# A change to a kernel

A Trainium2 kernel in raw Bass. Each change is traced through the code before it is run; then its result is given, and at the end why.

## The inputs

From the reference program:

~~~python
D_MODEL = 1024
BATCH = 1
SEQ = 1024
DEPTH = 1
DEC_BATCH = 8
DEC_SEQ = 8
PAST_LEN = 256
PAGE_SIZE = 128
POOL_WIDTH = D_MODEL // 4
SGU_WIDTH = D_MODEL // 4
ATT_WIDTH = D_MODEL // 2
MIX_WIDTH = POOL_WIDTH + SGU_WIDTH + ATT_WIDTH
POOL_WINDOWS = (2, 4, 8, 16)
POOL_GROUPS = len(POOL_WINDOWS)
POOL_GROUP_DIM = POOL_WIDTH // POOL_GROUPS
POOL_WMAX = max(POOL_WINDOWS)
POOL_BUF = POOL_WMAX - 1
SGU_GROUPS = 4
SGU_GROUP_DIM = SGU_WIDTH // SGU_GROUPS
SGU_CHUNK = 128
N_HEADS = 8
HEAD_DIM = ATT_WIDTH // N_HEADS
N_KV = 2
REP = N_HEADS // N_KV
N_BRANCH = 3
CMP_BLOCK = 32
CMP_HIDDEN = 2 * HEAD_DIM
SEL_BLOCK = 64
CMP_PER_SEL = SEL_BLOCK // CMP_BLOCK
N_SEL = 16
WINDOW = 512
Q_BLOCK = 128
FORCED_SCORE = 1e4
IN_WIDTH = POOL_WIDTH + 2 * SGU_WIDTH + ATT_WIDTH + N_BRANCH * 2 * N_KV * HEAD_DIM + N_HEADS * N_BRANCH
N_BUCKETS = 32
REL_MAX_DIST = 128
N_EXPERTS = 16
N_GROUPS = 4
EXPERTS_PER_GROUP = N_EXPERTS // N_GROUPS
TOP_K = 2
D_EXPERT = 512
LN_EPS = 1e-5
~~~

The reference program's inputs, by name, type and shape:

~~~text
x_prompt: float32 [1, 1024, 1024]
x_sample: float32 [8, 8, 1024]
cache_cmp_kv: float32 [1, 20, 128, 2, 2, 64]
cache_sel_kv: float32 [1, 20, 128, 2, 2, 64]
state_win_kv: float32 [1, 8, 256, 2, 2, 64]
state_pool: float32 [1, 8, 15, 256]
page_table: int32 [8, 2]
c_prompt: float32 [1, 1024]
c_sample: float32 [8, 1024]
w_in: float32 [1, 1024, 2072]
w_out: float32 [1, 1024, 1024]
pool_w: float32 [1, 4, 64, 64]
pool_scale: float32 [1, 256]
sgu_ln_g: float32 [1, 256]
sgu_ln_b: float32 [1, 256]
sgu_w: float32 [1, 4, 128, 128]
sgu_b: float32 [1, 4, 128]
cmp_pe: float32 [1, 2, 32, 64]
cmp_w1: float32 [1, 2, 2048, 128]
cmp_w2: float32 [1, 2, 128, 64]
rel_bias: float32 [32, 8]
w_mod: float32 [1, 1024, 6144]
b_mod: float32 [1, 6144]
ln_g: float32 [1, 2, 1024]
ln_b: float32 [1, 2, 1024]
router_w: float32 [1024, 16]
router_b: float32 [16]
moe_w_gate: float32 [1, 16, 1024, 512]
moe_w_up: float32 [1, 16, 1024, 512]
moe_w_down: float32 [1, 16, 512, 1024]
~~~

## The kernel

This version passes the check below. Parts that the changes do not touch are left out, as marked.

~~~python
import math
from contextlib import ExitStack
import numpy as np
import concourse.bass as bass
from concourse import mybir
F32, F32R, BF16, I32 = mybir.dt.float32, mybir.dt.float32r, mybir.dt.bfloat16, mybir.dt.int32
ALU, ACT, AX = mybir.AluOpType, mybir.ActivationFunctionType, mybir.AxisListType
P = 128
D = 1024
KT = D // P
SEQ, NB, JS = 1024, 8, 8
NS = NB * JS
NP_TILES = SEQ // P
NT = NP_TILES + 1
# ... lines 15 to 20 left out
HD, NKV, REP, NH = 64, 2, 4, 8
# ... lines 22 to 31 left out
MQ = 256
# ... lines 33 to 56 left out
def tile_rows(i):
    return P if i < NP_TILES else NS
# ... lines 59 to 137 left out
    c.high, = allocate(c, 0, ("high", END_ - L_, F32))
def memory_output(c):
    c.wo_parts, c.mix_parts, c.high = allocate(
        c, 1, ("wo_parts", 2 * KT * D, F32R), ("mix_parts", 4 * D, F32R), ("high_2", 6 * D + P, F32))
# ... lines 142 to 150 left out
def setup(nc, ctx, t):
# ... lines 152 to 155 left out
    c.sem = lambda name: ctx.enter_context(nc.semaphore(name))
# ... lines 157 to 179 left out
    c.page = ctx.enter_context(nc.sbuf_tensor("page", [1, NB * NPAGE], I32))
# ... lines 181 to 210 left out
    c.x_in, c.out_done, c.cph_in, c.page_in = c.sem("x_in"), c.sem("out_done"), c.sem("cph_in"), c.sem("page_in")
# ... lines 212 to 230 left out
def mod_load(c, sp, n):
# ... lines 232 to 234 left out
    src = c.t["w_mod"][0].rearrange("(k p) n -> p k n", p=P)[:, 4 * hh:4 * hh + 4, v * D:(v + 1) * D]
    sp.dma_start(c.modw[mod_place(n)], src).then_inc(c.modw_in[mod_place(n)], 16)
# ... lines 237 to 249 left out
    dve.wait_ge(c.mod_half_done, 2 * v + 2)
    if v == 0:
        dve.wait_ge(c.modb_in, 16 * 4)
    one = 0.0 if v in (0, 3) else 1.0
    m = c.modb[:, v, :]
    ins = dve.scalar_tensor_tensor(out=m, in0=c.bank(4 + v % 2)[:, 0:MQ], scalar=one, in1=m, op0=ALU.add, op1=ALU.add)
    if v == 4:
        ins.then_inc(c.fold_step, 1)
        dve.wait_ge(c.fold_step, 1)
        dve.wait_ge(c.ln1_in, 16 * 8)
        shift, scale, offset = c.modb[:, 3, :], c.ln1_g, c.ln1_b
        dve.tensor_tensor(offset, offset, m, ALU.mult).then_inc(c.fold_step, 1)
        dve.wait_ge(c.fold_step, 2)
        dve.tensor_tensor(shift, shift, offset, ALU.add)
        ins = dve.tensor_tensor(m, m, scale, ALU.mult)
    ins.then_inc(c.mods_ready, 1)
def mod_bias_load(c, pool):
    for q in range(4):
        src = bass.AP(tensor=c.t["b_mod"].tensor, offset=MQ * q, ap=[[0, 32], [D, 6], [1, MQ]])
        pool.dma_start(c.modb[32 * q:32 * q + 32, :, :], src).then_inc(c.modb_in, 16)
def first_norm_load(c, pool):
    for dst, name in ((c.ln1_g, "ln_g"), (c.ln1_b, "ln_b")):
        if name == "ln_b":
            pool.wait_ge(c.modT_read, 1)
        for q in range(4):
            src = bass.AP(tensor=c.t[name].tensor, offset=MQ * q, ap=[[0, 32], [1, MQ]])
            pool.dma_start(dst[32 * q:32 * q + 32, :], src).then_inc(c.ln1_in, 16)
def mod_store(c, pool, v):
    pool.wait_ge(c.mods_ready, max(v + 1, 5) if v == 3 else v + 1)
    for q in range(4):
        pool.dma_start(c.mod_d[:, v * D + MQ * q:v * D + MQ * q + MQ], c.modb[32 * q:32 * q + 9, v, :]).then_inc(c.mods_out, 16)
W_CHUNKS = ((0, 512), (512, 256), (KV0, 512), (KV0 + 512, 280), (Q0, 512))
def block_projection(c):
    nc, t, sem = c.nc, c.t, c.early_sem
    c_n = c.view(XH_ + 2 * D, D)
    onehot = c.view(MIX_, TABW)
    relb = c.view(MIX_ + TABW, NH)
    tab = c.view(MIX_ + TABW + NH, TABW)
    sgu_n = c.view(KVR_, 4, P)
    sgb_n = c.view(KVR_ + 512, P)
    c.cph1 = c.view(CPH_, 2304)
    trilT, blk64 = c.cph1[:, 1536:1664], c.cph1[:, 1664 + 512:1664 + 512 + 64]
    rep8 = c.cph1[:, 1664 + 576:1664 + 640]
    c_in, ident_in, tab_in, sgu_in, cph1_in, small_in = (sem(n) for n in (
        "c_in", "ident_in", "tab_in", "sgu_in", "cph1_in", "small_in"))
    silu_done, cT_zero, cT_ps, cT_done = sem("silu_done"), sem("cT_zero"), sem("cT_ps"), sem("cT_done")
    tab_ps, tab_done, c.tab_out, neg_set = sem("tab_ps"), sem("tab_done"), sem("tab_out"), sem("neg_set")
    sgu_ps, sgu_done, sguS_ps, modT_ps, modT_done, sguS_done = (sem(n) for n in (
        "sgu_ps", "sgu_done", "sguS_ps", "modT_ps", "modT_done", "sguS_done"))
    x = c.view(XH_, D)
    hT = [c.view(XH_ + D * (1 + s), KT, P) for s in range(2)]
    zp = [c.view(ZR_ + PW * s, PW) for s in range(3)]
    zuv = [c.view(ZR_ + 3 * PW + 2 * PW * s, 2, PW) for s in range(2)]
    kv = [c.view(KVR_ + 3 * KVW * s, 3, 2, P) for s in range(2)]
    dT = c.view(ZR_ + 3840, 4, P)
    first, same, prev = (c.cph1[:, 512 * n:512 * n + 512].rearrange("p (g t) -> p g t", g=4) for n in range(3))
    pb_new = c.cph1[:, 1664 + 256:1664 + 512].rearrange("p (g t) -> p g t", g=4)
    pb_buf = c.cph1[:, 1664:1664 + 256].rearrange("p (g t) -> p g t", g=4)
    stats, mv, rstd = c.st[:, 0:6], c.st[:, 8:10], c.st[:, 12:13]
    (xT_ready, h_act, h_dve, z_ready, z_act, z_dve, q_done, q_evac, kT_ready, kT_evac, pd_ready, pd_evac, po_ready,
     po_evac, sg_ready, sgo_ready, so_ready, so_evac, vn_ready, st_ready, sqrt_done, v_copied, sg_tmp,
     link) = (sem(n) for n in (
         "xT_ready", "h_act", "h_dve", "z_ready", "z_act", "z_dve", "q_done", "q_evac", "kT_ready", "kT_evac",
         "pd_ready", "pd_evac", "po_ready", "po_evac", "sg_ready", "sgo_ready", "so_ready", "so_evac", "vn_ready",
         "st_ready", "sqrt_done", "v_copied", "sg_tmp", "vn_link"))
    kv_out = [sem(f"kv_out{s}") for s in range(2)]
    p_out, sgv_out, rows_out = sem("p_out"), sem("sgv_out"), sem("rows_out")
    c.bias_in = c.sem("bias_in")
    smp = NP_TILES
    n_kv_out = [0, 0]
    with nc.Block() as block:
        @block.sync
        def _(sp):
            sp.dma_start(c_n[0:1, :], t["c_prompt"]).then_inc(c_in, 16)
            sp.dma_start(c_n[1:9, :], t["c_sample"]).then_inc(c_in, 16)
            sp.dma_start(c.ident, t["ident"]).then_inc(ident_in, 16)
            for n in range(4):
                mod_load(c, sp, n)
            sp.dma_start(x, t["x_prompt"][0, 0:P, :]).then_inc(c.x_in, 16)
            w_src = t["w_in"][0].rearrange("(k p) n -> p k n", p=P)
# ... lines 330 to 335 stand in the diff
            sp.dma_start(relb[0:NBUCK, :], t["rel_bias"]).then_inc(tab_in, 16)
            sp.dma_start(sgu_n, t["sgu_w"][0].rearrange("g i j -> i g j")).then_inc(sgu_in, 16)
# ... lines 338 to 343 stand in the diff
                (c.pool_sc, bass.AP(tensor=t["pool_scale"].tensor, offset=0, ap=[[1, P], [P, 2]])),
                (c.lnv_g, bass.AP(tensor=t["sgu_ln_g"].tensor, offset=0, ap=[[0, P], [1, PW]])),
                (c.lnv_b, bass.AP(tensor=t["sgu_ln_b"].tensor, offset=0, ap=[[0, P], [1, PW]])),
                (c.pbuf[0:NB * PBUF, :], t["state_pool"][0].rearrange("b r w -> (b r) w")),
                (c.page[0:1, :], t["page_table"].rearrange("(a b) q -> a (b q)", a=1)),
# ... lines 349 to 363 stand in the diff
            mod_load(c, sp, 5)
            load_x(2)
            for i in range(3, 6):
                load_x(i)
                mod_load(c, sp, 2 * i)
                mod_load(c, sp, 2 * i + 1)
            load_x(6)
            sp.wait_ge(c.mod_half_done, 12)
            sp.wait_ge(c.tab_out, 16)
            for a in range(4):
                load_bias(a)
            load_x(7)
            for a in range(4, 8):
                load_bias(a)
            load_x(8)
            sp.wait_ge(z_act, 3 * NT)
            for b in range(NB):
                rows = slice(JS * b, JS * b + JS)
                sp.dma_start(t["o_win_s"][0, b, PAST - JS:PAST].rearrange("s a g d -> s (a g d)"),
                             kv[smp % 2][rows, 2, :, :].rearrange("p a d -> p (a d)")).then_inc(rows_out, 16)
                sp.dma_start(t["o_pool_s"][0, b, PBUF - JS:PBUF, :], zp[smp % 3][rows, :]).then_inc(rows_out, 16)
            sp.wait_ge(rows_out, 32 * NB)
        @block.gpsimd
        def _(pool):
            mod_bias_load(c, pool)
            c.modT_read = modT_ps
            first_norm_load(c, pool)
            for i in range(NT):
                T, s = tile_rows(i), i % 2
                if i == 4:
                    pool.dma_start(t["o_pool_s"][0, :, 0:PBUF - JS, :], t["state_pool"][0, :, JS:PBUF, :]).then_inc(c.out_done, 16)
                    pool.dma_start(t["o_win_s"][0, :, 0:PAST - JS].rearrange("b s a g d -> b (s a g d)"),
                                   t["state_win_kv"][0, :, JS:PAST].rearrange("b s a g d -> b (s a g d)")).then_inc(c.out_done, 16)
                    c.out_total += 32
                pool.wait_ge(z_act, 3 * i + 3)
                for br in range(2):
                    cp = pool.tensor_copy(c.vs[0:T, i, br, :, :].rearrange("p g d -> p (g d)"), kv[s][0:T, 1 + br, 1, :])
                cp.then_inc(v_copied, 1)
                if i < smp:
                    outs = [("o_cmp_p", 0), ("o_sel_p", 1)] + ([("o_win_p", 2)] if i >= 4 else [])
                    for name, br in outs:
                        r0 = (i - 4 if br == 2 else i) * P
                        dst = t[name][0, 0, r0:r0 + P].rearrange("s a g d -> s (a g d)")
                        pool.dma_start(dst, kv[s][:, br, :, :].rearrange("p a d -> p (a d)")).then_inc(kv_out[s], 16)
                        n_kv_out[s] += 1
                else:
                    for name, br in (("o_cmp_s", 0), ("o_sel_s", 1)):
                        pool.dma_start(t[name][0].rearrange("b s a g d -> (b s) (a g d)"),
                                       kv[s][0:NS, br, :, :].rearrange("p a d -> p (a d)")).then_inc(kv_out[s], 16)
                        n_kv_out[s] += 1
                if i == smp - 1:
                    pool.dma_start(t["o_pool_p"][0, 0], zp[i % 3][P - PBUF:P, :]).then_inc(p_out, 16)
                if i == smp:
                    pool.wait_ge(vn_ready, NT)
                    pool.dma_start(t["o_sgu_s"][0].rearrange("b j w -> (b j) w"), c.vn[i % 2][0:NS, :]).then_inc(sgv_out, 16)
                for v in {1: (2,), 3: (3, 4), 4: (5,)}.get(i, ()):
                    mod_store(c, pool, v)
            pool.wait_ge(p_out, 16)
            pool.wait_ge(sgv_out, 16)
            pool.wait_ge(c.mods_out, 64 * 4)
            for s in range(2):
                pool.wait_ge(kv_out[s], 16 * n_kv_out[s])
        kv_dmas = {}
        total = [0, 0]
        for i in range(NT):
            total[i % 2] += (2 if i < 4 else 3) if i < smp else 2
            kv_dmas[i] = 16 * total[i % 2]
        @block.tensor
        def _(pe):
            def silu_turn():
                pe.wait_ge(ident_in, 16)
                pe.wait_ge(silu_done, 1)
                for k in range(KT):
                    mm = pe.transpose(c.bank(7)[:, 9 * k:9 * k + 9], c_n[0:9, k * P:(k + 1) * P], c.ident[0:9, 0:9])
                mm.then_inc(cT_ps, 1)
                pe.wait_ge(cT_done, 1)
            def modulation_turn(v):
                pe.wait_ge(c.mods_ready, v + 1)
                for m in range(2):
                    at = (2 * v + m) * P
# ... lines 444 to 466 left out
            def transposes(i):
                T = tile_rows(i)
                pe.wait_ge(c.x_in, 16 * (i + 1))
                if i >= 1:
                    pe.wait_ge(h_act, i)
                    pe.wait_ge(h_dve, i)
                for k in range(KT):
                    mm = pe.transpose(c.bank(k // 4)[:, (k % 4) * P:(k % 4) * P + T], x[0:T, k * P:(k + 1) * P],
                                      c.ident[0:T, 0:T])
                mm.then_inc(xT_ready, 1)
            def chunk(i, n):
                T = tile_rows(i)
# ... lines 479 to 481 left out
                if n == 0:
                    if i < smp:
# ... lines 484 to 487 left out
                if n == 2:
                    pe.wait_ge(z_act, 3 * i + 1)
                if n == 3:
                    pe.wait_ge(z_dve, i + 1)
                for k in range(KT):
                    mm = pe.matmul(c.bank(2 + n % 2)[0:T, 0:w], hT[i % 2][:, k, 0:T], c.w_in[:, k, a:a + w],
                                   start=(k == 0), stop=(k == KT - 1))
                mm.then_inc(z_ready, 1)
            def queries(i):
                T = tile_rows(i)
                if i == 0:
                    pe.wait_ge(c.w_in_in[4], 16)
                    pe.wait_ge(tab_done, 1)
                    pe.wait_ge(sgu_done, 2)
                else:
                    pe.wait_ge(q_evac, i)
                for j in range(REP):
                    for k in range(KT):
                        for g in range(NKV):
                            at = Q0 + HD * (REP * g + j)
                            mm = pe.matmul(c.bank(6)[HD * g:HD * g + HD, j * P:j * P + T], c.w_in[:, k, at:at + HD],
                                           hT[i % 2][:, k, 0:T], start=(k == 0), stop=(k == KT - 1))
                mm.then_inc(q_done, 1)
            def keys(i):
                T = tile_rows(i)
                pe.wait_ge(z_act, 3 * i + 3)
                if i >= 1:
                    pe.wait_ge(so_evac, i)
                else:
                    pe.wait_ge(sguS_done, 2)
                for br in range(2):
                    mm = pe.transpose(c.bank(7)[:, br * P:br * P + T], kv[i % 2][0:T, 1 + br, 0, :], c.ident[0:T, 0:T])
                mm.then_inc(kT_ready, 1)
            def pool_window(i):
                T = tile_rows(i)
                pe.wait_ge(kT_evac, i + 1)
                if i == 0:
                    pe.wait_ge(cph1_in, 16)
                    pe.wait_ge(small_in, 16 * 6)
                for g in range(4):
                    out = c.bank(7)[0:HD, g * P:g * P + T]
                    cols = slice(g * HD, (g + 1) * HD)
                    if i == 0:
                        mm = pe.matmul(out, zp[0][:, cols], first[:, g, :], start=True, stop=True)
                    elif i < smp:
                        pe.matmul(out, zp[(i - 1) % 3][:, cols], prev[:, g, :], start=True, stop=False)
                        mm = pe.matmul(out, zp[i % 3][:, cols], same[:, g, :], start=False, stop=True)
                    else:
                        n = NB * PBUF
                        pe.matmul(out, c.pbuf[0:n, cols], pb_buf[0:n, g, :], start=True, stop=False)
                        mm = pe.matmul(out, zp[i % 3][0:NS, cols], pb_new[0:NS, g, :], start=False, stop=True)
                mm.then_inc(pd_ready, 1)
            def pool_mix(i):
                T = tile_rows(i)
                pe.wait_ge(pd_evac, i + 1)
                for g in range(4):
                    lo = HD * (g % 2)
                    mm = pe.matmul(c.bank(7)[lo:lo + HD, (g // 2) * P:(g // 2) * P + T], c.pool_w[0:HD, g, :],
                                   dT[0:HD, g, 0:T], start=True, stop=True)
                mm.then_inc(po_ready, 1)
            def gating(i):
                T = tile_rows(i)
                pe.wait_ge(po_evac, i + 1)
                pe.wait_ge(vn_ready, i + 1)
                w = c.sgu_wT if i < smp else c.sgu_wS
                for g in range(4):
                    mm = pe.matmul(c.bank(7)[0:T, g * HD:(g + 1) * HD], w[0:T, g, 0:T],
                                   c.vn[i % 2][0:T, g * HD:(g + 1) * HD], start=True, stop=True)
                mm.then_inc(sg_ready, 1)
            def gating_out(i):
                T = tile_rows(i)
                pe.wait_ge(sgo_ready, i + 1)
                for m in range(2):
                    mm = pe.transpose(c.bank(7)[:, m * P:m * P + T], c.sgo[0:T, m * P:(m + 1) * P], c.ident[0:T, 0:T])
                mm.then_inc(so_ready, 1)
            silu_turn()
            for n in range(4):
                mod_products(c, pe, n)
            for v in range(2):
                modulation_turn(v)
# ... lines 568 to 574 stand in the diff
                if i >= 1:
                    keys(last)
                if i < NT:
                    chunk(i, 1)
                if i == 0:
# ... lines 580 to 585 stand in the diff
                    chunk(i, 2)
                if i >= 1:
                    pool_mix(last)
                    if i <= 4:
                        mod_products(c, pe, 2 * i + 2)
                        mod_products(c, pe, 2 * i + 3)
                    gating(last)
                if i < NT:
                    chunk(i, 3)
                if i >= 1:
                    gating_out(last)
                if i < NT:
                    queries(i)
        @block.scalar
        def _(act):
            def h_part(i):
                act.wait_ge(xT_ready, i + 1)
                if i >= 2:
                    act.wait_ge(q_done, i - 1)
                for k in range(4):
                    a = act.activation(hT[i % 2][:, k, :], c.bank(0)[:, k * P:(k + 1) * P], ACT.Identity,
                                       bias=c.modT[:, k, 0:1], scale=c.modT[:, KT + k, 0:1])
                a.then_inc(h_act, 1)
            act.wait_ge(c_in, 32)
            act.activation(c_n[0:9, :], c_n[0:9, :], ACT.Silu).then_inc(silu_done, 1)
            act.wait_ge(modT_done, 2)
# ... lines 612 to 618 stand in the diff
                    act.wait_ge(pd_ready, i - 1)
# ... lines 620 to 625 stand in the diff
                if i >= 2:
                    act.wait_ge(kv_out[s], kv_dmas[i - 2])
                    act.wait_ge(v_copied, i - 1)
                    act.wait_ge(kT_ready, i - 1)
                act.copy(kv[s][0:T, 0:2, :, :].rearrange("p b a d -> p (b a d)"), c.bank(2)[0:T, :]).then_inc(z_act, 1)
                act.wait_ge(z_ready, 4 * i + 4)
                act.copy(kv[s][0:T, 2, :, :].rearrange("p a d -> p (a d)"), c.bank(3)[0:T, 0:KVW])
                act.copy(c.gates[0:T, i, :], c.bank(3)[0:T, KVW:KVW + 24]).then_inc(z_act, 1)
                act.wait_ge(st_ready, i + 1)
                act.activation(rstd[0:T, :], mv[0:T, 1:2], ACT.Sqrt).then_inc(sqrt_done, 1)
        @block.vector
        def _(dve):
            links = [0]
            def linked(ins):
                links[0] += 1
                ins.then_inc(link, 1)
                dve.wait_ge(link, links[0])
            def h_part(i):
                dve.wait_ge(xT_ready, i + 1)
                if i >= 2:
                    dve.wait_ge(q_done, i - 1)
                if i < smp:
                    for k in range(4, KT):
                        a = dve.tensor_scalar(hT[i % 2][:, k, :], c.bank(1)[:, (k - 4) * P:(k - 3) * P],
                                              c.modT[:, KT + k, 0:1], c.modT[:, k, 0:1], ALU.mult, ALU.add)
                    a.then_inc(h_dve, 1)
                    return
                for k in range(KT):
                    src = c.bank(k // 4)[:, (k % 4) * P:(k % 4) * P + NS].rearrange("p (b j) -> p b j", b=NB)
                    dst = hT[i % 2][:, k, 0:NS].rearrange("p (b j) -> p b j", b=NB)
                    scale = c.modT[:, KT + k, 1:9].unsqueeze(2).to_broadcast([P, NB, JS])
                    shift = c.modT[:, k, 1:9].unsqueeze(2).to_broadcast([P, NB, JS])
                    linked(dve.tensor_tensor(dst, src, scale, ALU.mult))
                    a = dve.tensor_tensor(dst, dst, shift, ALU.add)
                a.then_inc(h_dve, 1)
            def table_and_gate_weights():
                dve.wait_ge(tab_ps, 1)
                dve.wait_ge(sgu_ps, 1)
                w = TABW // 3
                for n, b in enumerate((4, 5, 6)):
                    a = dve.tensor_copy(tab[0:NH, n * w:(n + 1) * w], c.bank(b)[0:NH, 0:w])
                a.then_inc(tab_done, 1)
                dve.wait_ge(cph1_in, 16)
                dve.tensor_tensor(c.sgu_wT, c.bank(7).rearrange("p (g i) -> p g i", g=4),
                                  trilT.unsqueeze(1).to_broadcast([P, 4, P]), ALU.mult).then_inc(sgu_done, 1)
                dve.tensor_copy(c.sgu_b, c.bank(6)[:, 400:404]).then_inc(sgu_done, 1)
                dve.wait_ge(sguS_ps, 1)
                dve.tensor_tensor(c.sgu_wS[0:NS, :, :], c.bank(7)[0:NS, 0:256].rearrange("p (g i) -> p g i", g=4),
                                  blk64[0:NS, :].unsqueeze(1).to_broadcast([NS, 4, NS]), ALU.mult).then_inc(sguS_done, 1)
                dve.tensor_copy(c.sgu_bS[0:NS, :], c.bank(7)[0:NS, 256:260]).then_inc(sguS_done, 1)
            dve.memset(relb[NBUCK:NBUCK + 1, :], NEG).then_inc(neg_set, 1)
            dve.memset(c.cT, 0.0).then_inc(cT_zero, 1)
            dve.wait_ge(cT_zero, 1)
            dve.wait_ge(cT_ps, 1)
            dve.tensor_copy(c.cT[:, :, 0:9], c.bank(7, 72).rearrange("p (k a) -> p k a", k=KT)).then_inc(cT_done, 1)
            for v in range(2):
                mod_vector(c, dve, v)
                dve.wait_ge(modT_ps, v + 1)
                src = c.bank(6)[:, 256 * v:256 * v + 256].rearrange("p (m q r) -> p q m r", m=2, q=4)[:, :, :, 0:9]
                dst = c.modT[:, KT * v:KT * v + KT, :].rearrange("p (q m) r -> p q m r", m=2)
                dve.tensor_copy(dst, src).then_inc(modT_done, 1)
            dve.wait_ge(modT_done, 2)
# ... lines 688 to 697 stand in the diff
                    dve.tensor_copy(c.kT[:, :, last * P:last * P + T],
                                    c.bank(7, 256).rearrange("p (b t) -> p b t", b=2)[:, :, 0:T]).then_inc(kT_evac, 1)
                if i < NT:
                    Ti = tile_rows(i)
                    dve.wait_ge(z_ready, 4 * i + 2)
                    dve.tensor_copy(zuv[i % 2][0:Ti, 1, :], c.bank(3)[0:Ti, 0:PW]).then_inc(z_dve, 1)
                if i >= 1:
                    dve.wait_ge(pd_ready, i)
                    if i >= 2:
                        dve.wait_ge(po_ready, i - 1)
                    dve.tensor_copy(dT[0:HD, :, 0:T], c.bank(7)[0:HD, :].rearrange("p (g t) -> p g t", g=4)[:, :, 0:T])\
                        .then_inc(pd_evac, 1)
                    dve.wait_ge(po_ready, i)
                    if i == 1:
                        dve.wait_ge(c.tab_out, 16)
                    for m in range(2):
                        a = dve.tensor_scalar(c.mix[:, m, last * P:last * P + T], c.bank(7)[:, m * P:m * P + T],
                                              c.pool_sc[:, m:m + 1], None, ALU.mult)
                    a.then_inc(po_evac, 1)
                    if i <= 4:
                        mod_vector(c, dve, i + 1)
                    bias = c.sgu_b if last < smp else c.sgu_bS
                    dve.wait_ge(sg_ready, i)
                    if i >= 2:
                        dve.wait_ge(so_ready, i - 1)
                    linked(dve.tensor_tensor(c.sgo[0:T, :].rearrange("p (g d) -> p g d", g=4),
                                             c.bank(7)[0:T, 0:PW].rearrange("p (g d) -> p g d", g=4),
                                             bias[0:T, :].unsqueeze(2).to_broadcast([T, 4, HD]), ALU.add))
                    dve.tensor_tensor(c.sgo[0:T, :], c.sgo[0:T, :], zuv[last % 2][0:T, 0, :], ALU.mult).then_inc(sgo_ready, 1)
                    dve.wait_ge(so_ready, i)
                    dve.tensor_copy(c.mix[:, 2:4, last * P:last * P + T],
                                    c.bank(7, 256).rearrange("p (m t) -> p m t", m=2)[:, :, 0:T]).then_inc(so_evac, 1)
                if i < NT:
                    v, vn = zuv[i % 2][0:Ti, 1, :], c.vn[i % 2][0:Ti, :]
                    dve.wait_ge(z_dve, i + 1)
                    linked(dve.bn_stats(stats[0:Ti, :], v))
                    linked(dve.bn_aggr(mv[0:Ti, :], stats[0:Ti, :]))
                    dve.tensor_scalar(mv[0:Ti, 1:2], mv[0:Ti, 1:2], EPS, None, ALU.add).then_inc(st_ready, 1)
                    dve.wait_ge(sqrt_done, i + 1)
                    linked(dve.reciprocal(rstd[0:Ti, :], rstd[0:Ti, :]))
                    linked(dve.tensor_scalar(vn, v, mv[0:Ti, 0:1], rstd[0:Ti, :], ALU.subtract, ALU.mult))
                    linked(dve.tensor_tensor(vn, vn, c.lnv_g[0:Ti, :], ALU.mult))
                    dve.tensor_tensor(vn, vn, c.lnv_b[0:Ti, :], ALU.add).then_inc(vn_ready, 1)
                    dve.wait_ge(q_done, i + 1)
                    dve.tensor_scalar(c.qT[:, :, i * P:i * P + Ti],
                                      c.bank(6).rearrange("p (j t) -> p j t", j=4)[:, :, 0:Ti], SCALE, None, ALU.mult)\
                        .then_inc(q_evac, 1)
C2_ = KVR_ + 5120
def block_compression(c):
    nc, t, sem = c.nc, c.t, c.early_sem
    NPAIR = (SEQ + NB * PAST) // 2
    nblk = NC_P + NC_S * NB
    xcT = c.view(W_, 2, CB // 2, 2 * nblk)
    w1 = c.view(W_ + 4 * NPAIR, 2, CB // 2, P)
    o = W_ + 4 * NPAIR + 2 * (CB // 2) * P
    NAT = 8
    nat = [c.view(KVR_ + 1024 + 512 * s, 2, 4, HD) for s in range(NAT)]
    pairs = [c.view(KVR_ + 512 * s, 4, 2, HD) for s in range(2)]
    w2 = c.view(o, 2, HD)
    pe_n = c.view(o + P, P)
    peT = c.view(o + 2 * P, 2, CB // 2)
    hid = c.view(o + 2 * P + 32, 2, 2, NC_P + NC_S * NB)
    assert o + 2 * P + 32 + 384 <= MIX_
    c.kcS = c.view(C2_, nblk)
    c.kc_bd = c.view(C2_ + 96, 2, NC_P)
    c.vc2 = c.view(C2_ + 160, 2, P)
    c.vcS = c.view(C2_ + 416, 2, HD)
    cw_in, pe_in = sem("cw_in"), sem("pe_in")
    nat_in = [sem(f"nat_in{s}") for s in range(NAT)]
    paired = sem("paired")
    nt_ps, nt_ev, pe_ps, pe_ev, hid_ps, hid_ev, kc_ps, kc_ev, zeroed = (sem(n) for n in (
        "nt_ps", "nt_ev", "pe_ps", "pe_ev", "hid_ps", "hid_ev", "kc_ps", "kc_ev", "zeroed"))
    c.gate_done = c.sem("gate_done")
    tiles = NPAIR // P
    n_dma = [0] * NAT
    need = []
    for n in range(tiles):
        n_dma[n % NAT] += 1 if n < 4 else 2
        need.append(16 * n_dma[n % NAT])
    with nc.Block() as block:
        @block.sync
        def _(sp):
            sp.dma_start(pe_n[0:32, :], t["cmp_pe"][0].rearrange("s (c q) d -> (s c) (q d)", q=2)).then_inc(pe_in, 16)
            for n in range(tiles):
                if n >= NAT:
                    sp.wait_ge(paired, n - NAT + 1)
                dst = nat[n % NAT].rearrange("p q a d -> p (q a d)")
                if n < 4:
                    src = t["o_cmp_p"][0, 0, n * 256:(n + 1) * 256].rearrange("(p q) s g d -> p (q s g d)", q=2)
                    sp.dma_start(dst, src).then_inc(nat_in[n % NAT], 16)
                else:
                    b = n - 4
                    for pg in range(NPAGE):
                        at = b * NPAGE + pg
                        page = sp.value_load(c.page[0:1, at:at + 1], min_val=0, max_val=t["cache_cmp_kv"].shape[1] - 1)
                        src = t["cache_cmp_kv"][0, bass.ds(page, 1)].rearrange("n (p q) s g d -> p (n q s g d)", q=2)
                        sp.dma_start(dst[64 * pg:64 * pg + 64, :], src).then_inc(nat_in[n % NAT], 16)
            sp.dma_start(c.view(CPH_, 1072), t["cph2"]).then_inc(c.cph_in, 16)
            sp.dma_start(c.view(CPH_ + 1072, P), t["cph3"]).then_inc(c.cph_in, 16)
        @block.tensor
        def _(pe):
            pe.wait_ge(pe_in, 16)
            pe.transpose(c.bank(7)[:, 0:32], pe_n[0:32, :], c.ident[0:32, 0:32]).then_inc(pe_ps, 1)
            for n in range(tiles):
                pe.wait_ge(paired, n + 1)
                if n >= 2:
                    pe.wait_ge(nt_ev, n - 1)
                for sg in range(4):
                    mm = pe.transpose(c.bank(n % 2)[:, sg * P:(sg + 1) * P],
                                      pairs[n % 2][:, sg, :, :].rearrange("p q d -> p (q d)"), c.ident)
                mm.then_inc(nt_ps, 1)
            pe.wait_ge(nt_ev, tiles)
            pe.wait_ge(cw_in, 32)
            for s in range(2):
                for k in range(CB // 2):
                    mm = pe.matmul(c.bank(2 + s)[:, 0:2 * nblk], w1[:, s, k, :], xcT[:, s, k, :],
                                   start=(k == 0), stop=(k == CB // 2 - 1))
                mm.then_inc(hid_ps, 1)
            pe.wait_ge(hid_ev, 1)
            for g in range(2):
                mm = pe.matmul(c.bank(6)[HD * g:HD * g + HD, 0:nblk], w2[:, 0, :], hid[:, 0, g, :], start=True, stop=True)
            pe.wait_ge(hid_ev, 2)
            for x in range(4):
                pe.matmul(c.bank(4)[32 * x:32 * x + 32, 0:HD], hid[:, 1, x % 2, 0:NC_P], w2[:, 1, :], start=True, stop=True)
# ... lines 822 to 872 left out
def block_prompt_attention(c):
# ... lines 874 to 993 left out
    with nc.Block() as block:
        @block.sync
        def _(sp):
# ... lines 997 to 1008 left out
            for g in range(NKV):
                src = rows[512 + 256 * g:768 + 256 * g].rearrange("(j d) n -> d j n", d=HD)
                sp.dma_start(c.w_out[HD * g:HD * g + HD, 4:8, :], src).then_inc(c.w_out_in, 16)
# ... lines 1012 to 1216 left out
        def _(act):
# ... lines 1218 to 1231 left out
            def turned(n):
                if n >= 2:
                    values_done(act, n - 2)
                for g in range(2):
                    what = ("pair", n, g, 0)
                    act.wait_ge(t_ps, number[what] + 1)
                    dst, src = pT[n % 2][:, g, :, :].rearrange("p k q -> p (k q)"), turn_bank(what)
                    if order[n][0] == "prompt":
                        w = min(4, blocks(n)) * P
                        act.copy(dst[:, 0:w], src[:, 0:w]).then_inc(r_act, 1)
                        continue
                    w = (blocks(n) - 1) * P
                    if w:
                        act.copy(dst[:, 0:w], src[:, 0:w])
                    act.copy(dst[0:NS, w:w + P], src[0:NS, w:w + P]).then_inc(r_act, 1)
# ... lines 1247 to 1278 left out
        def _(dve):
# ... lines 1280 to 1355 left out
            def sample_bias(g):
                what = ("s_bias", g)
                dve.wait_ge(t_ps, number[what] + 1)
                src = turn_bank(what)
                for half in range(2):
                    dve.tensor_copy(bS[:, g, half, 0:PAST], src[:, 0:PAST])
                    for dst, at in ((bS[:, g, half, PAST:], PAST), (bC[:, g, half, :], 272)):
                        dst = dst.rearrange("p (b j) -> p b j", b=NB)
                        rows = src[:, at:at + JS].unsqueeze(1).to_broadcast([P, NB, JS])
# ... lines 1365 to 1387 left out
            def sample_gather(u):
# ... lines 1389 to 1395 left out
                for g in range(2):
                    src = turn_bank(what)[:, HD * g:HD * g + HD]
                    if br == 2:
                        a = dve.tensor_scalar(acc[:, g, half, :], src, cf_d[:, g:g + 1], None, ALU.mult)
                    else:
                        a = dve.scalar_tensor_tensor(out=acc[:, g, half, :], in0=src, scalar=cf_d[:, g:g + 1],
# ... lines 1402 to 1411 left out
            def sample_out():
                what = ("s_out",)
                dve.wait_ge(t_ps, number[what] + 1)
                for g in range(2):
                    for r in range(REP):
                        lo = HD * g
                        src = turn_bank(what)[lo:lo + HD, 256 * g:256 * g + 256].rearrange("p (b r j) -> p b r j", b=NB, r=REP)[:, :, r, :]
                        a = dve.tensor_copy(c.mix[lo:lo + HD, 4 + r, SEQ:].rearrange("p (b j) -> p b j", b=NB), src)
# ... lines 1420 to 1470 left out
def block_output(c):
# ... lines 1472 to 1492 left out
    smp = NP_TILES
    with nc.Block() as block:
        @block.sync
        def _(sp):
            sp.dma_start(rw, t["router_w"].rearrange("(k p) e -> p k e", p=P)).then_inc(r_in, 16)
            sp.dma_start(c.rb, row_broadcast(t["router_b"], 0, NE)).then_inc(r_in, 16)
            def load_x(i):
                T = tile_rows(i)
                src = t["x_prompt"][0, i * P:(i + 1) * P, :] if i < smp else t["x_sample"].rearrange("b j d -> (b j) d")
                sp.dma_start(x1[i % 2][0:T, :], src).then_inc(x_in6[i], 16)
            sp.dma_start(g1, row_broadcast(c.mod_d, 2 * D, D)).then_inc(g1_in, 16)
            load_x(0)
# ... lines 1505 to 1508 left out
            load_x(1)
            for v, dst in ((2, g1s), (4, scale2s), (3, shift2s)):
                sp.dma_start(dst[0:NS, :], sample_rows(c, v)).then_inc(vec2_in, 16)
            for i in range(NT):
                T = tile_rows(i)
# ... lines 1514 to 1517 left out
                if i + 2 < NT:
                    sp.wait_ge(x1_out, 16 * (i + 1))
                    load_x(i + 2)
# ... lines 1521 to 1523 left out
        def _(pe):
            def project(i, first):
                T = tile_rows(i)
# ... lines 1527 to 1540 left out
            def turn(i):
                T = tile_rows(i)
# ... lines 1543 to 1548 left out
            def route(i):
                T = tile_rows(i)
# ... lines 1551 to 1568 left out
        def _(act):
            def high_parts(i):
                T = tile_rows(i)
# ... lines 1572 to 1574 left out
            def turned(i):
                T = tile_rows(i)
# ... lines 1577 to 1582 left out
            def variance(i):
                T = tile_rows(i)
# ... lines 1585 to 1603 left out
        def _(dve):
# ... lines 1605 to 1611 left out
            def residual(i):
                T = tile_rows(i)
                if i == smp:
# ... lines 1615 to 1617 left out
                dve.tensor_tensor(t0[0:T, :], c.psum[0:T, b:b + D], (g1 if i < smp else g1s)[0:T, :], ALU.mult).then_inc(o_ev, 1)
# ... lines 1619 to 1624 left out
            def normed(i):
                T = tile_rows(i)
# ... lines 1627 to 1634 left out
                linked(dve.scalar_tensor_tensor(out=out, in0=t0[0:T, :], scalar=less[0:T, :],
                                                in1=(scale2 if i < smp else scale2s)[0:T, :], op0=ALU.add, op1=ALU.mult))
                dve.scalar_tensor_tensor(out=out, in0=out, scalar=rstd[0:T, :], in1=(shift2 if i < smp else shift2s)[0:T, :],
# ... lines 1638 to 1645 left out
            def logits(i):
                T = tile_rows(i)
                dve.wait_ge(r_ps, i + 1)
                dve.tensor_copy(c.logits[0:T, i, :], c.bank(6)[0:T, 0:NE]).then_inc(r_ev, 1)
            def low_parts(i):
                T = tile_rows(i)
# ... lines 1652 to 1670 left out
def block_routing(c):
# ... lines 1672 to 1683 left out
    strict, before, place_n, tile_at, row = new(P), new(NE, NE), new(P), new(NT), new(1)
# ... lines 1685 to 1712 left out
    with nc.Block() as block:
# ... lines 1714 to 1810 left out
        def _(pe):
# ... lines 1812 to 1820 left out
            for n in range(2 * NT):
                T = tile_rows(n // 2)
# ... lines 1823 to 1826 left out
def load_expert(c, sp, e):
    for (p, nk, n), name in zip(PARTS, ("moe_w_gate", "moe_w_up", "moe_w_down")):
# ... lines 1829 to 1831 left out
        src = c.t[name][0, e].rearrange("(k p) f -> p k f", p=P) if isinstance(e, int) else \
            c.t[name][0, bass.ds(e, 1)].rearrange("a (k p) f -> p (a k) f", p=P)
        dst = c.raw[:, PART * p:PART * (p + 1)].rearrange("p (k f) -> p k f", k=nk)
        sp.dma_start(dst, src).then_inc(c.raw_in[p], 16)
def block_experts(c):
# ... lines 1837 to 1877 left out
    with nc.Block() as block:
        @block.sync
        def _(sp):
# ... lines 1881 to 1884 left out
            for n, src in enumerate((row_broadcast(t["ln_g"], D, D), row_broadcast(t["ln_b"], D, D),
                                     row_broadcast(c.mod_d, 5 * D, D))):
                sp.dma_start(c.raw[:, (NT + n) * D:(NT + n + 1) * D], src).then_inc(c.v_in, 16)
            for i in range(NT):
                T = tile_rows(i)
# ... lines 1890 to 2046 left out
def block_combine(c):
# ... lines 2048 to 2066 left out
    smp = NP_TILES
    with nc.Block() as block:
        @block.tensor
        def _(pe):
            for i in range(NT):
                T = tile_rows(i)
# ... lines 2073 to 2082 left out
        def _(pool):
            def fetch(i):
                T = tile_rows(i)
# ... lines 2086 to 2091 left out
        def _(act):
            for i in range(NT):
                T = tile_rows(i)
# ... lines 2095 to 2098 left out
            for i in range(NT):
                T = tile_rows(i)
# ... lines 2101 to 2107 left out
        def _(dve):
# ... lines 2109 to 2113 left out
            def residual(i):
                T = tile_rows(i)
                ac = acc[i % 2][0:T, :]
                dve.wait_ge(y_sum, i + 1)
                dve.tensor_tensor(ac, c.psum[0:T, D * (i % 4):D * (i % 4) + D], (g2 if i < smp else g2s)[0:T, :],
# ... lines 2119 to 2126 left out
            def normed(i):
                T = tile_rows(i)
# ... lines 2129 to 2144 left out
            normed(smp)
        @block.sync
        def _(sp):
            sp.dma_start(g2s[0:NS, :], sample_rows(c, 5)).then_inc(c.v_in, 16)
            for i in range(NT):
                T = tile_rows(i)
                sp.wait_ge(b_done, i + 1)
                dst = t["o_y_p"][0, i * P:(i + 1) * P, :] if i < smp else t["o_y_s"].rearrange("b j d -> (b j) d")
# ... lines 2153 to 2160 left out
INPUTS = ("x_prompt", "x_sample", "cache_cmp_kv", "cache_sel_kv", "state_win_kv", "state_pool", "page_table",
# ... lines 2162 to 2191 left out
~~~

## The check

Each version is built for the chip and then run in the instruction-level simulator with its race detector on. The run must end, and the outputs must be finite and agree with the reference within bounds. A version can fail by a data race, a semaphore race, a deadlock, NaN or inf, wrong values, a read of memory that it has not written, or a refusal by the build. The simulator fills memory that was never written with NaN and refuses most reads of bytes that still belong to an earlier tile.

## Change 1, to the kernel above

~~~diff
--- before.py
+++ after.py
@@ -330,6 +330,11 @@
             def load_w(n):
                 a, w = W_CHUNKS[n]
                 sp.dma_start(c.w_in[:, :, a:a + w], w_src[:, :, a:a + w]).then_inc(c.w_in_in[n], 16)
+            def load_x(i):
+                sp.wait_ge(xT_ready, i)
+                T = tile_rows(i)
+                src = t["x_prompt"][0, i * P:(i + 1) * P, :] if i < smp else t["x_sample"].rearrange("b j d -> (b j) d")
+                sp.dma_start(x[0:T, :], src).then_inc(c.x_in, 16)
             load_w(0)
             load_w(1)
             sp.dma_start(onehot[0:NBUCK + 1, :], t["onehot"]).then_inc(tab_in, 16)
@@ -338,6 +343,7 @@
             sp.dma_start(sgb_n[0:4, :], t["sgu_b"][0]).then_inc(sgu_in, 16)
             sp.dma_start(c.cph1, t["cph1"]).then_inc(cph1_in, 16)
             load_w(2)
+            load_x(1)
             load_w(3)
             for dst, src in (
                 (c.pool_w[0:HD, :, :], t["pool_w"][0].rearrange("g c d -> c g d")),
@@ -349,15 +355,9 @@
             ):
                 sp.dma_start(dst, src, allow_slow_non_contiguous=dst is c.pool_sc).then_inc(small_in, 16)
             load_w(4)
-            def load_x(i):
-                sp.wait_ge(xT_ready, i)
-                T = tile_rows(i)
-                src = t["x_prompt"][0, i * P:(i + 1) * P, :] if i < smp else t["x_sample"].rearrange("b j d -> (b j) d")
-                sp.dma_start(x[0:T, :], src).then_inc(c.x_in, 16)
             def load_bias(a):
                 src = bass.AP(tensor=c.tab_d.tensor, offset=FAR + P - 1 - TROWS * a, ap=[[TABW - 1, TROWS], [TROWS * TABW, NH], [1, NEAR]])
                 sp.dma_start(c.bias[TROWS * a:TROWS * a + TROWS], src).then_inc(c.bias_in, 16)
-            load_x(1)
             sp.wait_ge(tab_done, 1)
             sp.dma_start(c.tab_d, tab[0:NH, :].unsqueeze(1).to_broadcast([NH, TROWS, TABW])).then_inc(c.tab_out, 16)
             mod_load(c, sp, 4)
@@ -568,7 +568,7 @@
             transposes(0)
             for i in range(NT + 1):
                 last = i - 1
-                if i + 1 < NT:
+                if 1 <= i < smp:
                     transposes(i + 1)
                 if i < NT:
                     chunk(i, 0)
@@ -580,6 +580,7 @@
                     bias_table()
                     gate_weights()
                     sample_gate_weights()
+                    transposes(1)
                 if i >= 1:
                     pool_window(last)
                 if i < NT:
@@ -612,7 +613,7 @@
             h_part(0)
             for i in range(NT):
                 T, s = tile_rows(i), i % 2
-                if i + 1 < smp:
+                if 1 <= i < smp - 1:
                     h_part(i + 1)
                 act.wait_ge(z_ready, 4 * i + 1)
                 if i >= 2:
@@ -620,6 +621,8 @@
                     act.wait_ge(sgo_ready, i - 1)
                 act.copy(zp[i % 3][0:T, :], c.bank(2)[0:T, 0:PW])
                 act.copy(zuv[s][0:T, 0, :], c.bank(2)[0:T, PW:2 * PW]).then_inc(z_act, 1)
+                if i == 0:
+                    h_part(1)
                 act.wait_ge(z_ready, 4 * i + 3)
                 if i == 0:
                     act.wait_ge(sgu_ps, 1)
@@ -688,10 +691,10 @@
             h_part(0)
             for i in range(NT + 1):
                 last = i - 1
+                if i == 0:
+                    table_and_gate_weights()
                 if i + 1 < NT:
                     h_part(i + 1)
-                if i == 0:
-                    table_and_gate_weights()
                 if i >= 1:
                     T = tile_rows(last)
                     dve.wait_ge(kT_ready, i)
~~~

### Trace

1. The hunks, in order.
 - Sync: `load_x` is defined earlier with the same body (`xT_ready`, `x`, `c.x_in`).
 - Sync: `load_x(1)` now stands between `load_w(2)` and `load_w(3)`; its old place after `load_bias` goes.
 - PE: the loop head runs `transposes(i + 1)` only for `1 <= i < smp`; `transposes(1)` (banks 0, 1) follows `sample_gate_weights()`.
 - ACT: the loop head covers i = 1..6; `h_part(1)` follows the first `z_act` increment.
 - DVE: `table_and_gate_weights()` now precedes `h_part(1)`.

2. Trip counts. NT = 9, smp = 8. PE head: i = 1..7 gives transposes 2..8, plus 0 and 1 explicitly: nine, each once. ACT head: i = 1..6 gives `h_part` 2..7, plus 0 and 1: eight, so `h_act` ends at 8, what `transposes(8)` asks. DVE still runs 0..8. Ascending order holds everywhere.

3. Can the early `sp.wait_ge(xT_ready, 1)` block a DMA that PE needs first? Before `transposes(0)` PE runs `silu_turn`, products 0..3 and two modulation turns. These use c, ident and mod halves 0..3, all issued by sync earlier; `modb` comes from the pool queue, issued before `pool.wait_ge(c.modT_read, 1)`. `transposes(0)` wants `x_in` 16, also issued. Delayed behind the wait are only `load_w(3)`, the small loads and `load_w(4)`, needed by `chunk(0, 3)`, `pool_window(0)` and `queries(0)`. No cycle.

4. Is `x` overwritten early? `mm.then_inc(xT_ready, 1)` sits on the last of eight transposes; the Trainium skill's TensorE page says MATMULs complete in program order, so count 1 means all reads of `x` ended. Two x loads are never in flight together: load 1 needs `xT_ready` 1, which needs `x_in` 16. Load 2 needs `xT_ready` 2, which needs `x_in` 32. The thresholds stay unambiguous.

5. PE at i = 0: `chunk(0,0)`, `chunk(0,1)`, bias table, gate weights, sample gate weights, `transposes(1)`, `chunk(0,2)`, `chunk(0,3)`, `queries(0)`. Chunk 0 formerly followed the `h_act`/`h_dve` waits of `transposes(1)`. Does it still wait for hT[0]? The lines under `if n == 0: if i < smp:` are left out; at i = 8 no transposes precede the chunk, so it must already carry its own wait on `h_dve`, and a branch on `i < smp` matches ACT's share existing only there. That is consistent, though not printed.

6. DVE against PE. DVE does `h_part(0)`, then waits `tab_ps`, `sgu_ps`, `cph1_in`, `sguS_ps`. All three PE results now precede `transposes(1)`, so the old DVE order would have waited for `xT_ready` 2 before `sgu_done`; the moved table call answers that. Inputs `onehot`, `relb`, `sgu_n`, `sgb_n`, `cph1`, chunks 0 and 1 are issued before sync's new wait. After `sguS_done`, DVE waits `xT_ready` 2, then `z_ready` 2, already met. `chunk(0,3)` waits `z_dve` 1, given then.

7. ACT against PE. ACT waits `z_ready` 1, copies, raises `z_act` to 1, then waits `xT_ready` 2. `transposes(1)` asks `x_in` 32, `h_act` 1 and `h_dve` 1, all available without later ACT work. `chunk(0,2)` asks `z_act` 1: given before `h_part(1)`. Had `h_part(1)` stayed at the head, chunk 0 would still have run; no loop either way. The bodies of the three table helpers are unseen, but their printed DVE partners need nothing from ACT.

8. PSUM. `transposes(1)` writes banks 0, 1 after `h_act` 1 and `h_dve` 1. Meanwhile DVE may read bank 7 and ACT bank 2: other banks. Queries write bank 6 only after `tab_done` and `sgu_done` 2; `keys(0)` writes bank 7 after `sguS_done` 2. Both waits stay.

9. SBUF overlays. hT[1] lies at `XH_ + 2 * D`, the bytes of `c_n`; its last reader `silu_turn` ended before `cT_ps`, upstream of `transposes(0)`. ACT's kv copies overwrite `sgu_n`/`sgb_n`; the first waits `z_ready` 3, which follows all gate-weight reads on PE. ACT now writes zp[0] without waiting for `xT_ready` 2, but `z_ready` 1 already places it after products 0..3.

10. Sync later: `tab_done` comes from DVE without `xT_ready` 2; mod loads 4 and 5 follow products 0..3; `load_x(2)` waits `xT_ready` 2, reachable with x(1) already loaded. At i = 1, `transposes(2)` asks `x_in` 48 and h counts 2: met. A middle trip (i = 4) and the last are as before.

11. Forecast: pass. The riskiest access is `chunk(0,0)` reading hT[0] without the transposes' waits before it, resting on an unprinted wait in `chunk`; the new write of x(1) is closed by `sp.wait_ge(xT_ready, i)`. No deadlock, bank conflict or ambiguous count was found.

Verdict before the run: it passes the check (chance of passing: 90 in 100).

### Result

The version failed with a data race.

~~~text
RaceCondition: Single-core race (core 0)
READ(high) without proper synchronization with prior op WRITE(high) that updates small_in to 48, but this READ only waited on small_in >= 0. The prior op is SDMA packets on HWDGE queue of SP (qSPDynamicHW) engines 0,1,2,3,4,5,6,7,8,9,10,11,12,13,14,15 (#20 on engine 0).
Prior Instruction I-73 :  SP DMACopy out=[dt.float32@high_set+22666:[[26752, 128], [1, 256]]] in=[dt.float32@in_sgu_ln_g_set:[[0, 128], [1, 256]]] queue=qSPDynamicHW mode=Copy oob_is_err=True cce_op=AluOpType.bypass single_packet=False ant_dge_precooked=True  update:S[small_in]+=16
Current Instruction I-1973 : DVE TensorTensor wait:S[vn_link]>=4 out=[dt.float32@high_set+23178:[[26752, 128], [1, 256]]] in=[dt.float32@high_set+23178:[[26752, 128], [1, 256]], dt.float32@high_set+22666:[[26752, 128], [1, 256]]] op=AluOpType.mult  update:S[vn_link]++1
~~~

## Trying a fix

The message says that DVE's multiply by `c.lnv_g` (`in_sgu_ln_g`, after `vn_link` 4) never waited for the DMA that raises `small_in` to 48, the third of six. Formerly `load_x(1)` followed the small loads on the SP queue. As the Trainium skill's DMA page states, a semaphore increment lands after that engine's earlier writes, so `x_in` 32 ordered them before `transposes(1)`, `xT_ready` 2 and DVE's `h_part(1)`. Moving `load_x(1)` before `load_w(3)` removed that cover. PE's `small_in` wait in `pool_window(0)` comes too late. DVE needs the full 96, since six transfers share the semaphore. One wait before the first multiply at i = 0 also covers `c.lnv_b`; `c.pool_sc` follows `po_ready` 1, hence PE's wait. The early load stays.

~~~diff
--- before.py
+++ after.py
@@ -740,4 +740,6 @@
                     linked(dve.reciprocal(rstd[0:Ti, :], rstd[0:Ti, :]))
                     linked(dve.tensor_scalar(vn, v, mv[0:Ti, 0:1], rstd[0:Ti, :], ALU.subtract, ALU.mult))
+                    if i == 0:
+                        dve.wait_ge(small_in, 16 * 6)
                     linked(dve.tensor_tensor(vn, vn, c.lnv_g[0:Ti, :], ALU.mult))
                     dve.tensor_tensor(vn, vn, c.lnv_b[0:Ti, :], ALU.add).then_inc(vn_ready, 1)
~~~

The list has six entries, so 96 means that both normalisation vectors have landed, and later trips inherit the order. Sync issues all six after `xT_ready` 1, which DVE's pending work cannot delay, so the wait closes no cycle. No count or space changes. A second hidden dependence on `x_in` 32 could remain in left-out lines, likely in `chunk` or the table helpers; the other printed readers have their own waits. Chance of passing: 88 in 100.

The patched version passed the check.

The run confirms that one wait for `small_in` 96 removes the reported race and adds no deadlock; the patched version was not run on a chip. It cures the fault and keeps the early `load_x(1)`. DVE's first multiply now also waits for the five small loads it does not read, `c.lnv_b` for the next instruction among them, since one semaphore counts all six. Not every other printed reader has its own wait: sync reads `c.page` in the next block with none, but it first passed `sp.wait_ge(z_act, 3 * NT)`, which follows PE's `small_in` wait. The forecast's "likely in `chunk` or the table helpers" is a guess at left-out lines.

## Why change 1 failed

The Trainium skill's DMA page gives the deciding rule: an engine's semaphore write lands only after every earlier write from that engine. A later load on the same queue that uses all 16 engines, as the 128-partition load of `x` does here, also vouches with its full count for the earlier ones; it says nothing of loads issued after it. At i = 0 `sqrt_done` 1 leads back to DVE's own `st_ready` 1 and to `z_ready` 4. Some of the lines of `chunk` before `z_ready` 4 are left out, but the message's `small_in >= 0` shows that no wait there covers these loads. A chip could be harmed too: nothing makes the data land before DVE reads it, though stale bytes there were not observed in a run.

The trace in hindsight. Step 3 went wrong. It listed the "small loads" among those "needed by `chunk(0, 3)`, `pool_window(0)` and `queries(0)`", asking only whether the delay could deadlock. It took PE for their only consumer and left out DVE's reads of `c.lnv_g` and `c.lnv_b`.

Step 4 showed the early load safe for `x`, but never asked which older DMAs its completion had vouched for.

The printed code showed it: among the printed lines of the failing version, `small_in` is waited on only in `pool_window`, and the diff moves `load_x(1)` from behind the six-entry loop to before it. Walking DVE's first trip, from `z_dve` through `sqrt_done` to the `lnv_g` multiply, gives no wait that descends from those loads. Step 11 then named `chunk(0,0)` as the riskiest access, which was not the place reported.

To carry over. When a DMA is moved ahead of others on its queue, list the loads it used to follow, and check that each reader of them has its own wait or another path, since the moved load's full 16-engine completion may have been their only guard.
